# A change to a kernel

A Trainium2 kernel in Tile for eight cores. Each change is traced through the code before it is run; then its result is given, and at the end why.

## The inputs

From the reference program:

~~~python
D_MODEL = 1024
BATCH = 1
SEQ = 2048
DEPTH = 2
CTX_LEN = 256
GRID_W = 64
HG_HEADS = 4
HG_DK = 64
HG_DV = 64
HG_W = HG_HEADS * HG_DV
MLA_HEADS = 4
MLA_NOPE = 128
MLA_ROPE = 64
MLA_DV = 128
MLA_Q_RANK = 256
MLA_KV_RANK = 128
MLA_QK = MLA_NOPE + MLA_ROPE
MLA_W = MLA_HEADS * MLA_DV
MLA_SCALE = MLA_QK ** -0.5
GLA_HEADS = 4
GLA_DK = 32
GLA_DV = 64
GLA_GATE_RANK = 16
GLA_TAU = 16.0
GLA_W = GLA_HEADS * GLA_DV
MIX_W = HG_W + MLA_W + GLA_W
CHUNK = 64
Q_BLOCK = 128
ROPE_BASE = 10000.0
ROPE_FREQS = MLA_ROPE // 4
NORM_EPS = 1e-6
FORGET_MIN = 1e-6
DEEPNORM_ALPHA = (2 * DEPTH) ** 0.25
DEEPNORM_BETA = (8 * DEPTH) ** -0.25
IN_SPLITS = (HG_HEADS * HG_DK, HG_HEADS * HG_DK, HG_HEADS * HG_DK, HG_W, HG_W,
             MLA_Q_RANK, MLA_KV_RANK, MLA_ROPE, MLA_W,
             GLA_HEADS * GLA_DK, GLA_HEADS * GLA_DK, GLA_W, GLA_GATE_RANK, GLA_GATE_RANK, GLA_W)
IN_W = sum(IN_SPLITS)
kernel_name = "hymba_hgrn2_mla_gla_prefix_trunk"
F32 = jnp.float32
def setup_float32(seed: int = 0) -> dict:
    key = jax.random.key(0)
    ks = jax.random.split(key, 19)
    def nrm(k, shape, s):
        return jax.random.normal(k, shape, F32) * s
    D = D_MODEL
    return {
        "x": nrm(ks[0], (BATCH, SEQ, D), 1.0),
        "c": nrm(ks[1], (BATCH, D), 1.0),
        "ctx": nrm(ks[2], (BATCH, CTX_LEN, D), 1.0),
        "c_ctx": nrm(ks[3], (D,), 1.0),
        "w_mod": nrm(ks[4], (DEPTH, D, 3 * D), 0.5 * D ** -0.5),
        "b_mod": nrm(ks[5], (DEPTH, 3 * D), 0.02),
        "w_in": nrm(ks[6], (DEPTH, D, IN_W), D ** -0.5),
        "w_out": nrm(ks[7], (DEPTH, MIX_W, D), DEEPNORM_BETA * MIX_W ** -0.5),
        "ln_g": 1.0 + nrm(ks[8], (DEPTH, D), 0.02),
        "ln_b": nrm(ks[9], (DEPTH, D), 0.02),
        "hg_lb_logits": nrm(ks[10], (DEPTH, 2, HG_HEADS * HG_DK), 0.5),
        "hg_norm_g": 1.0 + nrm(ks[11], (DEPTH, HG_DV), 0.02),
        "mla_q_norm_g": 1.0 + nrm(ks[12], (DEPTH, MLA_Q_RANK), 0.02),
        "mla_kv_norm_g": 1.0 + nrm(ks[13], (DEPTH, MLA_KV_RANK), 0.02),
        "mla_w_uq": nrm(ks[14], (DEPTH, MLA_Q_RANK, MLA_HEADS * MLA_QK), MLA_Q_RANK ** -0.5),
        "mla_w_ukv": nrm(ks[15], (DEPTH, MLA_KV_RANK, MLA_HEADS * (MLA_NOPE + MLA_DV)),
                          MLA_KV_RANK ** -0.5),
        "gla_w_a2": nrm(ks[16], (DEPTH, 2, GLA_GATE_RANK, GLA_HEADS * GLA_DK),
                         GLA_GATE_RANK ** -0.5),
        "gla_b_a": nrm(ks[17], (DEPTH, 2, GLA_HEADS * GLA_DK), 0.1),
        "gla_norm_g": 1.0 + nrm(ks[18], (DEPTH, GLA_DV), 0.02),
    }
def setup_float32(seed=0):
    import zlib
    import numpy as np
    out = dict(_drawn_inputs(seed))
    spreads = {}
    factors = {'ctx': 8.0,
     'c_ctx': 8.0,
     'b_mod': 8.0,
     'hg_lb_logits': 8.0,
     'hg_norm_g': 8.0,
     'mla_q_norm_g': 8.0,
     'mla_kv_norm_g': 8.0,
     'mla_w_uq': 8.0,
     'mla_w_ukv': 3.131,
     'gla_w_a2': 6.224,
     'gla_b_a': 8.0,
     'gla_norm_g': 8.0}
    for name, (base, spread) in spreads.items():
        noise = np.random.default_rng([zlib.crc32(name.encode()), seed]).standard_normal(out[name].shape)
        drawn = base * np.exp(spread * noise) if base else spread * noise
        out[name] = __import__('jax').numpy.asarray(drawn.astype(out[name].dtype))
    for name, factor in factors.items():
        out[name] = (out[name] * factor).astype(out[name].dtype)
    return out
def setup_inputs():
    return {k: jnp.asarray(v).astype(jnp.bfloat16) for k, v in setup_float32(0).items()}
~~~

## The kernel

This version passes the check below. Parts that the changes do not touch are left out, as marked.

~~~python
import numpy as np
import concourse.bass as bass
import concourse.tile as tile
from concourse import mybir
from concourse.kernels.custom_comms.mesh import tile_mesh_allgather_device
DBG = None
F32, F16, BF16 = mybir.dt.float32, mybir.dt.float16, mybir.dt.bfloat16
U8 = mybir.dt.uint8
ACT = mybir.ActivationFunctionType
ALU = mybir.AluOpType
AX = mybir.AxisListType
N, NL, NC = 288, 256, 32
ALPHA = 4.0 ** 0.25
EPS = 1e-6
LOG_FMIN = float(np.log(1e-6))
SC_Q = (192.0 ** -0.5) / 32.0
GROUPS = [list(range(8))]
C_HQ, C_HF, C_HI, C_HG, C_CQ, C_CKV, C_KR, C_MG, C_GQ, C_GK, C_GV, C_GA, C_GG = (
    0, 256, 768, 1024, 1280, 1536, 1664, 1728, 2240, 2368, 2496, 2752, 2784)
def input_shard_spec():
    ax = ("core_a", "core_b", "hbm")
    return {"x": (None, ax, None), "ctx": (None, ax, None), "w_mod": (None, None, ax), "b_mod": (None, ax)}
# ... lines 23 to 47 left out
def kernel(tc, ins, outs):
    nc = tc.nc
    V, S, G, PE = nc.vector, nc.scalar, nc.gpsimd, nc.tensor
# ... lines 51 to 59 left out
    with contextlib.ExitStack() as es:
        P1 = es.enter_context(tc.sbuf_pool(name="p1", bufs=1))
        PW = es.enter_context(tc.sbuf_pool(name="pw", bufs=2))
        PX = es.enter_context(tc.sbuf_pool(name="px", bufs=1))
        PC = es.enter_context(tc.sbuf_pool(name="pc", bufs=5))
        PK = es.enter_context(tc.sbuf_pool(name="pk", bufs=7))
        DR = es.enter_context(tc.tile_pool(name="dr", bufs=1, space=bass.MemoryType.DRAM))
        PS = es.enter_context(tc.psum_pool(name="ps", bufs=1))
        def t1(shape, dt, tag):
            return P1.tile(shape, dt, tag=tag, name=tag)
        def tw(shape, dt, tag):
            return PW.tile(shape, dt, tag=tag, name=tag)
        def wk(shape=(128, N), dt=F32):
            return PK.tile(list(shape), dt, tag="w", name="w")
        gcount = [0]
        def pg(dt=F32, cols=512):
            gcount[0] += 1
            return PS.tile([128, cols], dt, tag="g%d" % (gcount[0] % 3), name="g%d" % (gcount[0] % 3))
        acount = [0]
        def pa(dt=F32, cols=512):
            acount[0] += 1
            return PS.tile([128, cols], dt, tag="a%d" % (acount[0] % 2), name="a%d" % (acount[0] % 2))
        scount = [0]
        def psS():
            scount[0] += 1
            return PS.tile([128, 512], F32, tag="s%d" % (scount[0] % 3), name="s%d" % (scount[0] % 3))
        def mm(o, l, r, st, sp):
            PE.matmul(o, lhsT=l, rhs=r, start=st, stop=sp, skip_group_check=True)
        S.preload_act_table_set("natural_log_exp_and_others")
        id32 = t1([128, 128], F32, "id32")
# ... lines 90 to 98 left out
        def stage(name, ap, n):
            row[name] = off[0]
            nc.scalar.dma_start(out=stg[off[0]:off[0] + n, :], in_=ap)
            off[0] += n
# ... lines 103 to 120 left out
        def wchunk(l, c0, M, src="w_in"):
            t = PC.tile([128, 8, 288], BF16, tag="wch", name="wch")
            nc.sync.dma_start(out=t[:, :, 0:M], in_=ins[src][l, :, c0:c0 + M].rearrange("(k p) f -> p k f", p=128))
            return t
# ... lines 125 to 139 left out
        def ones(v, tag):
            t = t1([128, 128], F32, tag)
            V.memset(t[:], v)
            return t
# ... lines 144 to 156 left out
        def pc(name, i=0):
            return prm[:, row[name] + i:row[name] + i + 1]
# ... lines 159 to 183 left out
        for l in range(2):
            for j in range(3):
                o = pm[:, l * 6 + j * 2:l * 6 + j * 2 + 2]
                for k in range(8):
                    for hi, s_ in enumerate((sch, scl)):
                        mm(o, wm[:, l, k, j * 128:(j + 1) * 128],
                           s_[:].rearrange("p (c k) -> p k c", c=2)[:, k, :], k == 0 and hi == 0, k == 7 and hi == 1)
        mpay = t1([128, 6, 2], F32, "mpay")
        V.tensor_tensor(mpay[:], pm[:, 0:12].rearrange("p (a c) -> p a c", c=2),
# ... lines 193 to 210 left out
        V.memset(epst[:], EPS)
        def rsqrt(o, ps, newton=False):
            n = ps.shape[1]
            S.activation(o, ps, ACT.Ln, bias=epst[:])
            S.activation(o, o, ACT.Exp, scale=-0.5)
            if newton:
                t = wk()
                V.tensor_mul(t[:, :n], o, o)
                V.scalar_tensor_tensor(t[:, :n], ps, EPS, t[:, :n], ALU.add, ALU.mult)
                V.tensor_scalar(t[:, :n], t[:, :n], -0.5, 1.5, ALU.mult, ALU.add)
                V.tensor_mul(o, o, t[:, :n])
        def bc8(ap, n=8):
            return ap.unsqueeze(1).to_broadcast([128, n, ap.shape[1]])
        def layer_norm(src, dst):
# ... lines 225 to 235 left out
            rstd = wk()
            rsqrt(rstd[:], ps[:, :N], True)
            V.tensor_tensor(dst[:], dst[:], bc8(rstd[:]), ALU.mult)
        def softplus_neg(o, z):
            S.activation(o, z, ACT.Exp, scale=-1.0)
            G.tensor_scalar(o, o, 1e30, 1.0, ALU.min, ALU.add)
            S.activation(o, o, ACT.Ln)
        for l in range(2):
            L0 = l == 0
            xsp = DR.tile([128, 8 * N], F32, tag="xsp%d" % l, name="xsp%d" % l)
            nc.scalar.dma_start(out=xsp[:, :], in_=xT[:].rearrange("p a n -> p (a n)"))
# ... lines 247 to 256 left out
            dump("hh%d" % l, hh[:].rearrange("p a b -> p (a b)"))
            def proj(wt_, o_, M, two):
                ps = pg()
                for k in range(8):
                    lt = wt_[:, k, o_:o_ + M]
                    if two:
                        mm(ps[:M, :N], lt, hh[:, k, :], k == 0, False)
                        mm(ps[:M, :N], lt, hl[:, k, :], False, k == 7)
                    else:
                        mm(ps[:M, :N], lt, hh[:, k, :], k == 0, k == 7)
                return ps
            kpay = t1([128, 3, N], F16, "kpay")
            wc = wchunk(l, C_CKV, 192)
            wuq = t1([128, 2, 768], BF16, "wuq")
            wukv = t1([128, 1024], BF16, "wukv")
            nc.scalar.dma_start(out=wuq[:], in_=ins["mla_w_uq"][l].rearrange("(k p) f -> p k f", p=128))
            nc.scalar.dma_start(out=wukv[:], in_=ins["mla_w_ukv"][l])
            zk = proj(wc, 0, 128, True)
            zks = wk()
            V.tensor_copy(zks[:], zk[:, :N])
            sqk = wk()
            S.activation(sqk[:], zks[:], ACT.Square)
            pk = pg()
            mm(pk[:, :N], on128[:], sqk[:], True, True)
            rk = wk()
            rsqrt(rk[:], pk[:, :N], True)
            V.tensor_mul(zks[:], zks[:], rk[:])
            V.tensor_copy(kpay[:, 0, :], zks[:])
            V.tensor_sub(kpay[:, 1, :], zks[:], kpay[:, 0, :])
            wkr = t1([128, 8, 128], BF16, "wkr")
            sv = wc[:, :, 128:192]
            V.tensor_copy(wkr[:, :, 0:64], sv)
            for a in range(2):
                for b in range(2):
                    V.tensor_copy(wkr[:, :, 64 + a * 32 + b * 16:64 + a * 32 + b * 16 + 16],
                                  sv[:, :, a * 32 + (1 - b) * 16:a * 32 + (1 - b) * 16 + 16])
            def rope(ps, dst_hi, dst_lo, dup=None):
                ta = wk([64, N])
                tb = wk([64, N])
                V.tensor_mul(ta[:], ps[0:64, :N], cs[0:64, :])
                V.tensor_mul(tb[:], ps[64:128, :N], cs[64:128, :])
                V.tensor_add(ta[:], ta[:], tb[:])
                return ta
            zr = proj(wkr, 0, 128, True)
            kr = rope(zr, None, None)
            V.tensor_copy(kpay[0:64, 2, :], kr[:])
            V.tensor_sub(kpay[64:128, 2, :], kr[:], kpay[0:64, 2, :])
            kall = t1([128, 8, 3 * N], F16, "kall")
            tile_mesh_allgather_device(tc, kall[:], kpay[:].rearrange("p a n -> p (a n)"), "R p f -> S p R f", replica_groups=GROUPS, stream="k")
            dump("kpay%d" % l, kpay[:].rearrange("p a n -> p (a n)"))
            q3 = t1([128, 3, N], F16, "q3")
            k6 = t1([128, 6, N], F16, "k6")
            g6 = t1([128, 6, N], F32, "g6")
            def silu_to(o, ps, gain=None):
                e = wk()
                softplus_neg(e[:], ps[:, :N])
                S.activation(e[:], e[:], ACT.Exp, scale=-1.0)
                if gain is None:
                    V.tensor_mul(o, ps[:, :N], e[:])
                else:
                    V.scalar_tensor_tensor(o, ps[:, :N], gain, e[:], ALU.mult, ALU.mult)
            for d in range(2):
                wc = wchunk(l, C_HF + d * 256, 256)
                for p in range(2):
                    z = proj(wc, p * 128, 128, L0)
                    e = wk()
                    softplus_neg(e[:], z[:, :N])
                    gi = d * 3 + p
                    if L0:
                        V.tensor_scalar(g6[:, gi, :], e[:], -1.0, LOG_FMIN, ALU.mult, ALU.max)
                        S.activation(e[:], e[:], ACT.Exp, scale=-1.0)
                        V.tensor_scalar(k6[:, gi, :], e[:], -1.0, 1.0, ALU.mult, ALU.add)
                    else:
                        S.activation(e[:], e[:], ACT.Exp, scale=-1.0)
                        ci = d * 2 + p
                        V.tensor_scalar(k6[:, gi, :], e[:], noml[:, ci:ci + 1], oml[:, ci:ci + 1], ALU.mult, ALU.add)
                        V.tensor_scalar(e[:], e[:], oml[:, ci:ci + 1], lbt[:, ci:ci + 1], ALU.mult, ALU.add)
                        V.tensor_scalar(e[:], e[:], 1e-6, None, ALU.max)
                        S.activation(g6[:, gi, :], e[:], ACT.Ln)
            sg = t1([128, 4, N], F16, "sg")
            wc = wchunk(l, C_GA, 288)
            z = proj(wc, 0, 32, L0)
            gah = wk([32, N], F16)
            gal = wk([32, N], F16)
            S.copy(gah[:], z[0:32, :N])
            V.tensor_sub(gal[:], z[0:32, :N], gah[:])
            for d in range(2):
                u = pg()
                mm(u[:, :N], wa2[:, l, d, :], gah[:], True, False)
                mm(u[:, :N], wa2[:, l, d, :], gal[:], False, True)
                ba = pc("ba", l * 2 + d)
                au = wk()
                S.activation(au[:], u[:, :N], ACT.Abs, bias=ba)
                S.activation(au[:], au[:], ACT.Exp, scale=-1.0)
                S.activation(au[:], au[:], ACT.Ln, bias=1.0)
                gi = d * 3 + 2
                V.tensor_scalar(g6[:, gi, :], u[:, :N], ba, 0.0, ALU.add, ALU.min)
                V.tensor_sub(g6[:, gi, :], g6[:, gi, :], au[:])
                V.tensor_scalar(g6[:, gi, :], g6[:, gi, :], 1.0 / 16.0, -20.0, ALU.mult, ALU.max)
            for p in range(2):
                z = proj(wc, 32 + p * 128, 128, L0)
                silu_to(sg[:, 2 + p, :], z, pc("gn", l))
            wc = wchunk(l, C_GQ, 256)
            z = proj(wc, 128, 128, L0)
            S.copy(k6[:, 2, :], z[:, :N])
            S.copy(k6[:, 5, :], z[:, :N])
            z = proj(wc, 0, 128, L0)
            S.mul(q3[:, 2, :], z[:, :N], 32.0 ** -0.5)
            wc = wchunk(l, C_HQ, 256)
            for p in range(2):
                z = proj(wc, p * 128, 128, L0)
                silu_to(q3[:, p, :], z)
            v = t1([128, 3, 512], F16, "v")
            wvs = [wchunk(l, C_HI, 256), wchunk(l, C_GV, 256)]
            for t in range(3):
                M = 128 if t < 2 else 32
                ps = pg()
                for hf, (c0, o0) in enumerate(((C_HI, 0), (C_GV, 256))):
                    for k in range(8):
                        lo_ = hl[:, k, t * 128:t * 128 + M]
                        hi_ = hh[:, k, t * 128:t * 128 + M]
                        mm(ps[:M, o0:o0 + 256], hi_, wvs[hf][:, k, 0:256], k == 0, (k == 7) and not L0)
                        if L0:
                            mm(ps[:M, o0:o0 + 256], lo_, wvs[hf][:, k, 0:256], False, k == 7)
                S.copy(v[:M, t, :], ps[:M, :])
            wukT = t1([128, 4, 128], BF16, "wukT")
            pt = pg(BF16, 1024)
            for h in range(4):
                PE.transpose(pt[:, h * 128:(h + 1) * 128], wukv[:, h * 256:h * 256 + 128], idb[:])
            V.tensor_copy(wukT[:].rearrange("p h d -> p (h d)"), pt[:, 0:512])
            wqr = t1([128, 2, 4, 128], BF16, "wqr")
            for k in range(2):
                sv = wuq[:, k].rearrange("p (h e) -> p h e", h=4)[:, :, 128:192]
                V.tensor_copy(wqr[:, k, :, 0:64], sv)
                for a in range(2):
                    for b in range(2):
                        V.tensor_copy(wqr[:, k, :, 64 + a * 32 + b * 16:64 + a * 32 + b * 16 + 16],
                                      sv[:, :, a * 32 + (1 - b) * 16:a * 32 + (1 - b) * 16 + 16])
            wc = wchunk(l, C_CQ, 256)
            zq = [None, None]
            pq = pg()
            for j in range(2):
                z = proj(wc, j * 128, 128, True)
                zq[j] = wk()
                V.tensor_copy(zq[j][:], z[:, :N])
                sqq = wk()
                S.activation(sqq[:], zq[j][:], ACT.Square)
                mm(pq[:, :N], on256[:], sqq[:], j == 0, j == 1)
            rq = wk()
            rsqrt(rq[:], pq[:, :N])
            qn = t1([128, 2, 2, N], F16, "qn")
            for j in range(2):
                V.scalar_tensor_tensor(zq[j][:], zq[j][:], pc("qg", l * 2 + j), rq[:], ALU.mult, ALU.mult)
                V.tensor_scalar(zq[j][:], zq[j][:], SC_Q, None, ALU.mult)
                S.copy(qn[:, 0, j, :], zq[j][:])
                V.tensor_sub(qn[:, 1, j, :], zq[j][:], qn[:, 0, j, :])
            qa = t1([128, 2, 1152], F16, "qa")
            qr = t1([128, 2, 1152], F16, "qr")
            V.memset(qr[64:128, 1, :], 0.0)
            def put(dst, h, src, eng_copy):
                eng_copy(dst[:, h * 256:(h + 1) * 256], src[:, 0:NL])
                eng_copy(dst[:, 1024 + h * 32:1024 + (h + 1) * 32], src[:, NL:N])
            for h in range(4):
                ps = pg()
                for k in range(2):
                    for x_ in range(2):
                        mm(ps[:, :N], wuq[:, k, h * 192:h * 192 + 128], qn[:, x_, k, :], k == 0 and x_ == 0, k == 1 and x_ == 1)
                nh = wk([128, N], F16)
                nl = wk([128, N], F16)
                S.copy(nh[:], ps[:, :N])
                V.tensor_sub(nl[:], ps[:, :N], nh[:])
                ps = pg()
                mm(ps[:, :N], wukT[:, h, :], nh[:], True, False)
                mm(ps[:, :N], wukT[:, h, :], nl[:], False, True)
                qt = wk()
                V.tensor_scalar(qt[:], ps[:, :N], pc("kg", l), None, ALU.mult)
                put(qa[:, 0], h, qt, lambda o, i: S.copy(o, i))
                for (a, b, c_, d_) in ((h * 256, (h + 1) * 256, 0, NL), (1024 + h * 32, 1024 + (h + 1) * 32, NL, N)):
                    V.tensor_sub(qa[:, 1, a:b], qt[:, c_:d_], qa[:, 0, a:b])
                ps = pg()
                for k in range(2):
                    for x_ in range(2):
                        mm(ps[:, :N], wqr[:, k, h, :], qn[:, x_, k, :], k == 0 and x_ == 0, k == 1 and x_ == 1)
                qq = rope(ps, None, None)
                for (a, b, c_, d_) in ((h * 256, (h + 1) * 256, 0, NL), (1024 + h * 32, 1024 + (h + 1) * 32, NL, N)):
                    V.tensor_copy(qr[0:64, 0, a:b], qq[:, c_:d_])
                    V.tensor_copy(qr[64:128, 0, a:b], qq[:, c_:d_])
                    V.tensor_sub(qr[0:64, 1, a:b], qq[:, c_:d_], qr[0:64, 0, a:b])
            dump("qa%d" % l, qa[:].rearrange("p a n -> p (a n)"))
            wc = wchunk(l, C_HG, 256)
            for p in range(2):
                z = proj(wc, p * 128, 128, L0)
                silu_to(sg[:, p, :], z, pc("hn", l))
            mg = t1([128, 4, N], F32, "mg")
            for p2 in range(2):
                wc = wchunk(l, C_MG + p2 * 256, 256)
                for p in range(2):
                    z = proj(wc, p * 128, 128, L0)
                    silu_to(mg[:, p2 * 2 + p, :], z)
            pre = t1([128, 6, N], F32, "pre")
            msg = t1([128, 6, N], F32, "ex")
            G.memset(msg[:], 1.0)
            G.memset(msg[:, :, 0:1], 0.0)
            G.memset(msg[:, :, NL:NL + 1], 0.0)
            V.tensor_tensor_scan(pre[:].rearrange("p g n -> p (g n)"), msg[:].rearrange("p g n -> p (g n)"),
                                 g6[:].rearrange("p g n -> p (g n)"), 0.0, ALU.mult, ALU.add)
            tot = t1([128, 6, 2], F32, "tot")
            V.tensor_copy(tot[:, :, 0:1], pre[:, :, NL - 1:NL])
            V.tensor_copy(tot[:, :, 1:2], pre[:, :, N - 1:N])
            V.tensor_sub(pre[:, 3:6, :], g6[:, 3:6, :], pre[:, 3:6, :])
            cbw = pre[:, 3:6, :]
            dump("pre%d" % l, pre[:].rearrange("p a n -> p (a n)"))
            dump("k6%d" % l, k6[:].rearrange("p a n -> p (a n)"))
            dump("q3%d" % l, q3[:].rearrange("p a n -> p (a n)"))
            dump("v%d" % l, v[:, 0:2].rearrange("p a n -> p (a n)"))
            B = [pre[:, 0:3, :], cbw]
            kd = [k6[:, 0:3, :], k6[:, 3:6, :]]
            ed = t1([128, 6, N], F32, "ex")
            for (a, b) in ((0, NL), (NL, N)):
                V.tensor_tensor(ed[:, 0:3, a:b], pre[:, 0:3, b - 1:b].to_broadcast([128, 3, b - a]), pre[:, 0:3, a:b], ALU.subtract)
            V.tensor_scalar(ed[:, 3:6, :], cbw, -1.0, None, ALU.mult)
            S.activation(ed[:], ed[:], ACT.Exp)
            kdec = t1([128, 6, N], F16, "kqdec")
            V.tensor_mul(kdec[:], ed[:], k6[:])
            kdT = t1([128, 3, 768], F16, "kdT")
            for t in range(3):
                M = 128 if t < 2 else 32
                pt = pg(F16, 1024)
                for g in range(6):
                    PE.transpose(pt[:M, g * 128:(g + 1) * 128], kdec[:, g, t * 128:t * 128 + M], idh[:])
                S.copy(kdT[:M, t, :], pt[:M, 0:768])
            upay = t1([128, 396], mybir.dt.int32, "upay")
            ubt = upay[:, 384:396].bitcast(F32)
            us = upay[:, 0:384].bitcast(F16).rearrange("p (s g v) -> p s g v", s=2, g=6)
            for s in range(2):
                ph = pg()
                pl = pg()
                for d in range(2):
                    for g in range(3):
                        gi = d * 3 + g
                        for ti, t in enumerate((0, 1) if s == 0 else (2,)):
                            M = 128 if t < 2 else 32
                            st, sp = ti == 0, s == 1 or ti == 1
                            if g < 2:
                                mm(ph[:, (d * 2 + g) * 128:(d * 2 + g + 1) * 128], kdT[:M, t, gi * 128:(gi + 1) * 128], v[:M, t, g * 128:(g + 1) * 128], st, sp)
                            else:
                                mm(pl[:, d * 256:(d + 1) * 256], kdT[:M, t, gi * 128:(gi + 1) * 128], v[:M, t, 256:512], st, sp)
                for a in range(2):
                    for d in range(2):
                        V.tensor_copy(us[64 * a:64 * a + 64, s, d * 3:d * 3 + 2, :],
                                      ph[64 * a:64 * a + 64, :].rearrange("p (d g c) -> p d g c", d=2, g=2)[:, d, :, 64 * a:64 * a + 64])
                for a in range(4):
                    V.tensor_copy(us[32 * a:32 * a + 32, s, 2::3, :],
                                  pl[32 * a:32 * a + 32, :].rearrange("p (d c) -> p d c", d=2)[:, :, 64 * a:64 * a + 64])
                V.tensor_copy(ubt[:, s * 6:s * 6 + 6].unsqueeze(2), tot[:, :, s:s + 1])
            uall = t1([128, 8, 396], mybir.dt.int32, "uall")
            tile_mesh_allgather_device(tc, uall[:], upay[:], "R p f -> S p R f", replica_groups=GROUPS, stream="u")
# ... lines 514 to 528 left out
            HD = [(0, 2), (2, 4), (4, 8)]
            def halves(ap, h, n):
                vw = ap[:, :, 0:n].rearrange("p g (b w) -> p g b w", w=2 * h)
                return vw[:, :, :, 0:h], vw[:, :, :, h:2 * h]
# ... lines 533 to 536 left out
            for h in [128, 64, 32, 16, 8]:
# ... lines 538 to 552 left out
                for d in range(2):
                    q_ = PW.tile([128, 8, N], F16, tag="qb", name="qb")
                    k_ = PW.tile([128, 3, N], F16, tag="kb", name="kb")
# ... lines 556 to 570 left out
                    if h == 128:
                        for hf in range(2):
                            ps = pg()
                            for g in ((0, 1) if hf == 0 else (2,)):
                                e0, e1 = HD[g]
                                jc, ic = (0, 128) if d == 0 else (128, 0)
                                mm(ps[:, (e0 % 4) * 128:(e0 % 4) * 128 + (e1 - e0) * 128].rearrange("p (e n) -> p e n", n=128),
                                   k_[:, g, jc:jc + 128], q_[:, e0:e1, ic:ic + 128], True, True)
                            S.copy(s128[:, d, hf * 4:hf * 4 + 4, :], ps[:].rearrange("p (e n) -> p e n", n=128))
                if h in (64, 32):
                    for t in range(2):
                        ps = pg()
                        for d in range(2):
                            for b in range(64 // h):
                                for g in range(3):
# ... lines 586 to 589 left out
                                    mm(ps[r_:r_ + h, e0 * h:e1 * h].rearrange("p (e n) -> p e n", n=h),
                                       kb[d][:, g, c0 + jo:c0 + jo + h], qb[d][:, e0:e1, c0 + io:c0 + io + h], True, True)
                        for r_ in range(0, 128, h):
                            i0 = r_ ^ h
                            S.copy(sf[r_:r_ + h, t, :, i0:i0 + h], ps[r_:r_ + h, 0:8 * h].rearrange("p (e n) -> p e n", n=h))
                if h <= 16:
                    for part in range(2):
                        ps = pg()
                        for t in (range(2) if part == 0 else (0,)):
                            for qq_ in (range(4) if part == 0 else (0,)):
                                c0 = t * 128 + qq_ * 32 if part == 0 else NL
                                for d in range(2):
                                    for g in range(3):
# ... lines 603 to 605 left out
                                        io = h if d == 0 else 0
                                        mm(o[:, :, :, io:io + h], kb[d][:, g, c0:c0 + 32], i_[:, :, :, io:io + h], True, True)
                        w = 512 if part == 0 else 256
                        np_ = 128 if part == 0 else 32
# ... lines 610 to 617 left out
            for d in range(2):
# ... lines 619 to 626 left out
                for part in range(2):
# ... lines 628 to 630 left out
                    for t in (range(2) if part == 0 else (2,)):
                        qd = PW.tile([128, 8, 128], F32, tag="qb", name="qd")
# ... lines 633 to 637 left out
                        for qq_ in (range(4) if part == 0 else (0,)):
                            c0 = t * 128 + qq_ * 32
                            o0 = (t % 2) * 256
                            for g in range(3):
                                e0, e1 = HD[g]
                                mm(ps[32 * qq_:32 * qq_ + 32, o0 + e0 * 32:o0 + e1 * 32].rearrange("p (e i) -> p e i", i=32),
                                   kd8[:, g, c0:c0 + 32], qd[:, e0:e1, qq_ * 32:qq_ * 32 + 32], True, True)
                    mb = mk[:np_, d, :].unsqueeze(1).to_broadcast([np_, w // 32, 32])
                    v3 = lambda a: a[:np_, 0:w].rearrange("p (a b) -> p a b", b=32)
# ... lines 647 to 661 left out
            def rows(e):
                return (e // 2, 64 * (e % 2), 64) if e < 4 else (2, 32 * (e - 4), 32)
            ol = t1([128, 4, N], F32, "g6")
            for ft in range(4):
                ps = pg()
                for a in range(2):
# ... lines 668 to 670 left out
                    for t in range(2):
                        mm(o[:, t * 128:(t + 1) * 128], ve(t), sf[:, t, e, :], True, False)
                        mm(o[:, t * 128:(t + 1) * 128], ve(1 - t), s128[:, 1 - t, e, :], False, True)
                    mm(o[:, NL:N], ve(2, 0, 32), sfc[:, e, :], True, True)
                S.copy(ol[:, ft, :], ps[:, :N])
            dump("ol%d" % l, ol[:].rearrange("p a n -> p (a n)"))
# ... lines 677 to 679 left out
            V.tensor_mul(bm[:, :, 8:16], bv(0), mt[:, :, 8:16])
            V.tensor_mul(bm[:, :, 16:24], bv(1), mt[:, :, 16:24])
            inc = t1([128, 6, 24], F32, "inc")
            V.tensor_tensor_scan(inc[:].rearrange("p g n -> p (g n)"), msg24[:].rearrange("p g n -> p (g n)"),
                                 bm[:].rearrange("p g n -> p (g n)"), 0.0, ALU.mult, ALU.add)
            wt = t1([128, 6, 24], F32, "wt")
            for s in range(3):
                c0 = 8 * s
                V.tensor_tensor(wt[:, 0:3, c0:c0 + 8], inc[:, 0:3, c0 + 7:c0 + 8].to_broadcast([128, 3, 8]), inc[:, 0:3, c0:c0 + 8], ALU.subtract)
            V.tensor_sub(wt[:, 3:6, :], inc[:, 3:6, :], bm[:, 3:6, :])
            V.tensor_tensor(wt[:, :, 0:8], wt[:, :, 0:8], inc[:, :, 15:16].to_broadcast([128, 6, 8]), ALU.add)
            S.activation(wt[:], wt[:], ACT.Exp)
            V.tensor_mul(wt[:], wt[:], mt[:])
            sin = t1([128, 2, 384], F16, "sin")
            acct = t1([128, 3, 384], F32, "ex")
            acc, tmp = acct[:, 0:2], acct[:, 2]
            for s, lst in ((0, [(1, r, r) for r in range(8)] + [(0, r, 8 + r) for r in range(8)]), (1, [(1, r, 16 + r) for r in range(8)])):
                if s == 1 and not L0:
                    continue
                for n_, (sg_, r, wi_) in enumerate(lst):
                    src = uall[:, r, sg_ * 192:(sg_ + 1) * 192].bitcast(F16).rearrange("p (g v) -> p g v", g=6)
                    wv = wt[:, :, wi_:wi_ + 1].to_broadcast([128, 6, 64])
                    dst = acc[:, s] if n_ == 0 else tmp
                    V.tensor_tensor(dst.rearrange("p (g v) -> p g v", g=6), src, wv, ALU.mult)
                    if n_:
                        V.tensor_add(acc[:, s], acc[:, s], tmp)
                V.tensor_copy(sin[:, s, :], acc[:, s])
            yh = t1([128, 8, N], F16, "yh")
            yl = t1([128, 8, N], F16, "hl")
            def put_y(i, src, n0, n1):
                S.copy(yh[:, i, n0:n1], src)
                if L0:
                    V.tensor_sub(yl[:, i, n0:n1], src, yh[:, i, n0:n1])
            for ft in range(4):
                ps = pg()
                for a in range(2):
                    e = ft * 2 + a
                    g, r_, K = rows(e)
                    for s, (n0, n1) in enumerate(((0, NL), (NL, N))):
                        if s == 1 and not L0:
                            continue
                        for d in range(2):
                            gi = d * 3 + g
                            mm(ps[64 * a:64 * a + 64, n0:n1], sin[r_:r_ + K, s, gi * 64:(gi + 1) * 64], qdec[r_:r_ + K, gi, n0:n1], d == 0, d == 1)
                ne = N if L0 else NL
                V.tensor_add(ol[:, ft, :ne], ol[:, ft, :ne], ps[:, :ne])
                osq = wk()
                S.activation(osq[:, :ne], ol[:, ft, :ne], ACT.Square)
                pn = pg()
                mm(pn[:, :ne], onblk[:], osq[:, :ne], True, True)
                ro = wk()
                rsqrt(ro[:, :ne], pn[:, :ne])
                V.tensor_mul(ol[:, ft, :ne], ol[:, ft, :ne], ro[:, :ne])
                V.tensor_mul(ol[:, ft, :ne], ol[:, ft, :ne], sg[:, ft, :ne])
                put_y(ft if ft < 2 else ft + 4, ol[:, ft, :ne], 0, ne)
            dump("yrec%d" % l, yh[:, 0:2, 0:NL])
            vt = t1([128, 18, 2, 128], F16, "slotA")
            for kt in range(18):
                pt = pa(F16, 1024)
                for x_ in range(2 if L0 else 1):
                    if kt < 16:
                        src = kall[:, kt // 2, x_ * N + (kt % 2) * 128:x_ * N + (kt % 2) * 128 + 128]
                    else:
                        a = 4 * (kt - 16)
                        src = kall[:, a:a + 4, x_ * N + NL:x_ * N + N]
                        if True:
                            kc = tw([128, 4, 32], F16, "kc")
                            V.tensor_copy(kc[:], src)
                            src = kc[:].rearrange("p a b -> p (a b)")
                    PE.transpose(pt[:, x_ * 128:(x_ + 1) * 128], src, idh[:])
                w = 256 if L0 else 128
                S.copy(vt[:, kt].rearrange("p x d -> p (x d)")[:, 0:w], pt[:, 0:w])
            def keys(c, x_):
                if c < 4:
                    return kall[:, 2 * c:2 * c + 2, x_ * N:x_ * N + NL], 512
                return kall[:, :, x_ * N + NL:x_ * N + N], 256
            units = [(h, t) for h in range(4) for t in range(2)] + ([(4, 0)] if L0 else [])
            for (h, t) in units:
                q0 = h * 256 + t * 128
                chunks = range(5) if h < 4 else [4]
                cs_ = slice(0, 5) if h < 4 else slice(4, 5)
                nk = len(chunks)
                nm = tw([128, 8], F32, "nm")
                lsum = tw([128, 8], F32, "lsum")
                pr = PX.tile([128, 2304], F16, tag="pr", name="pr")
                for c in chunks:
                    ps = psS()
                    passes = [(qa[:, 0], 0), (qa[:, 1], 0), (qa[:, 0], 1), (qr[:, 0], 2), (qr[:, 1], 2)]
                    for i_, (qs, x_) in enumerate(passes):
                        rh, w = keys(c, x_)
                        o = ps[:, :w].rearrange("p (a b) -> p a b", a=rh.shape[1])
                        mm(o, qs[:, q0:q0 + 128], rh, i_ == 0, i_ == 4)
                    V.tensor_reduce(nm[:, c:c + 1], ps[:, :w], AX.X, ALU.max)
                    V.tensor_scalar(nm[:, c:c + 1], nm[:, c:c + 1], -32.0, None, ALU.mult)
                    S.activation(pr[:, c * 512:c * 512 + w], ps[:, :w], ACT.Exp, bias=nm[:, c:c + 1], scale=32.0, accum_out=lsum[:, c:c + 1])
                mn = tw([128, 1], F32, "mn")
                V.tensor_reduce(mn[:], nm[:, cs_], AX.X, ALU.min)
                wc_ = tw([128, 8], F32, "wcs")
                S.activation(wc_[:, cs_], nm[:, cs_], ACT.Exp, bias=mn[:], scale=-1.0)
                V.tensor_mul(lsum[:, cs_], lsum[:, cs_], wc_[:, cs_])
                rl = tw([128, 1], F32, "rl")
                V.tensor_reduce(rl[:], lsum[:, cs_], AX.X, ALU.add)
                V.reciprocal(rl[:], rl[:])
                V.tensor_scalar(wc_[:, cs_], wc_[:, cs_], rl[:], None, ALU.mult)
                dg = tw([128, 5, 128], F16, "dg")
                G.tensor_tensor(dg[:, cs_, :], idh[:].unsqueeze(1).to_broadcast([128, nk, 128]),
                                wc_[:, cs_].unsqueeze(2).to_broadcast([128, nk, 128]), ALU.mult)
                ptT = PX.tile([128, 18, 128], F16, tag="ptT", name="ptT")
                kts = list(range(18)) if h < 4 else [16, 17]
                for b0 in range(0, len(kts), 4):
                    pt = pa()
                    ks_ = kts[b0:b0 + 4]
                    for i_, kt in enumerate(ks_):
                        mm(pt[:, i_ * 128:(i_ + 1) * 128], pr[:, kt * 128:(kt + 1) * 128], dg[:, kt // 4, :], True, True)
                    S.copy(ptT[:, ks_[0]:ks_[0] + len(ks_), :],
                           pt[:, 0:128 * len(ks_)].rearrange("p (a b) -> p a b", b=128))
                po = pa()
                first = True
                for kt in kts:
                    for x_ in range(2 if L0 else 1):
                        mm(po[:, :128], vt[:, kt, x_, :], ptT[:, kt, :], first, kt == kts[-1] and (x_ == 1 or not L0))
                        first = False
                oh = tw([128, 128], F16, "oh")
                olo = tw([128, 128], F16, "olo")
                S.activation(oh[:], po[:, :128], ACT.Copy, scale=kg16[:, l:l + 1])
                if L0:
                    V.scalar_tensor_tensor(olo[:], po[:, :128], kg16[:, l:l + 1], oh[:], ALU.mult, ALU.subtract)
                pv = pa()
                for hh_ in ([h] if h < 4 else range(4)):
                    a, b = (0, 128) if h < 4 else (hh_ * 32, hh_ * 32 + 32)
                    n0, n1 = (t * 128, t * 128 + 128) if h < 4 else (NL, N)
                    wv_ = wukv[:, hh_ * 256 + 128:hh_ * 256 + 256]
                    mm(pv[:, a:b], wv_, oh[:, a:b], True, not L0)
                    if L0:
                        mm(pv[:, a:b], wv_, olo[:, a:b], False, True)
                yt = tw([128, 128], F32, "yt")
                for hh_ in ([h] if h < 4 else range(4)):
                    a, b = (0, 128) if h < 4 else (hh_ * 32, hh_ * 32 + 32)
                    n0, n1 = (t * 128, t * 128 + 128) if h < 4 else (NL, N)
                    V.scalar_tensor_tensor(yt[:, a:b], pv[:, a:b], 16.0, mg[:, hh_, n0:n1], ALU.mult, ALU.mult)
                    put_y(2 + hh_, yt[:, a:b], n0, n1)
            dump("ymla%d" % l, yh[:, 2:6, 0:NL])
            ne = N if L0 else NL
            xrl = t1([128, 8, N], F32, "slotB")
            nc.scalar.dma_start(out=xrl[:].rearrange("p a n -> p (a n)"), in_=xsp[:, :])
            rr = t1([128, 8, N], F32, "slotA")
            if not L0:
                V.memset(rr[:, :, NL:N], 0.0)
            for b in range(8):
                if b % 2 == 0:
                    wc = wchunk(l, b * 128, 256, "w_out")
                ps = pg()
                for k in range(8):
                    mm(ps[:, :ne], wc[:, k, (b % 2) * 128:(b % 2) * 128 + 128], yh[:, k, :ne], k == 0, k == 7 and not L0)
                    if L0:
                        mm(ps[:, :ne], wc[:, k, (b % 2) * 128:(b % 2) * 128 + 128], yl[:, k, :ne], False, k == 7)
                for c, (n0, n1) in enumerate(((0, NL), (NL, N))):
                    if c == 1 and not L0:
                        continue
                    V.tensor_scalar(rr[:, b, n0:n1], ps[:, n0:n1], mod[:, l, c, 16 + b:17 + b], None, ALU.mult)
                V.scalar_tensor_tensor(rr[:, b, :ne], xrl[:, b, :ne], ALPHA, rr[:, b, :ne], ALU.mult, ALU.add)
            layer_norm(rr, rr)
            xT = rr
            for b in range(8):
                V.tensor_scalar(xT[:, b, :], rr[:, b, :], pc("lg", l * 8 + b), pc("lb", l * 8 + b), ALU.mult, ALU.add)
            dump("xT%d" % l, xT[:].rearrange("p a n -> p (a n)"))
        fin = t1([128, 2, 1024], BF16, "g6")
        for t in range(2):
            for bh in range(2):
                ps = pg()
                for b in range(4):
                    PE.transpose(ps[:, b * 128:(b + 1) * 128], xT[:, bh * 4 + b, t * 128:(t + 1) * 128], id32[:])
                V.tensor_copy(fin[:, t, bh * 512:(bh + 1) * 512], ps[:])
                fall = t1([128, 8, 512], BF16, "kall" if bh else "slotB")
                tile_mesh_allgather_device(tc, fall[:], fin[:, t, bh * 512:(bh + 1) * 512], "R p f -> S p R f",
                                           replica_groups=GROUPS, stream="o")
                for q in range(2):
                    (nc.sync if q else nc.scalar).dma_start(
                        out=out[0, :, :].rearrange("(r t p) d -> t p r d", t=2, p=128)[t, :, 4 * q:4 * q + 4, bh * 512:(bh + 1) * 512],
                        in_=fall[:, 4 * q:4 * q + 4, :])
~~~

## The check

Each version is built for the chip and then run in the instruction-level simulator with its race detector on. The run must end, and the outputs must be finite and agree with the reference within bounds. A version can fail by a data race, a semaphore race, a deadlock, NaN or inf, wrong values, a read of memory that it has not written, or a refusal by the build. The simulator fills memory that was never written with NaN and refuses most reads of bytes that still belong to an earlier tile. Tile gives a tile its slot at its first write; tiles of one tag take their slots in the order in which the code first writes them, while other ready work may be reordered; a deadlock over slots is found when the kernel is built.

## Change 1, to the kernel above

~~~diff
--- before.py
+++ after.py
@@ -318,7 +318,7 @@
             for d in range(2):
                 wc = wchunk(l, C_HF + d * 256, 256)
                 for p in range(2):
-                    z = proj(wc, p * 128, 128, L0)
+                    z = proj(wc, p * 128, 128, False)
                     e = wk()
                     softplus_neg(e[:], z[:, :N])
                     gi = d * 3 + p
@@ -335,7 +335,7 @@
                         S.activation(g6[:, gi, :], e[:], ACT.Ln)
             sg = t1([128, 4, N], F16, "sg")
             wc = wchunk(l, C_GA, 288)
-            z = proj(wc, 0, 32, L0)
+            z = proj(wc, 0, 32, False)
             gah = wk([32, N], F16)
             gal = wk([32, N], F16)
             S.copy(gah[:], z[0:32, :N])
@@ -354,17 +354,17 @@
                 V.tensor_sub(g6[:, gi, :], g6[:, gi, :], au[:])
                 V.tensor_scalar(g6[:, gi, :], g6[:, gi, :], 1.0 / 16.0, -20.0, ALU.mult, ALU.max)
             for p in range(2):
-                z = proj(wc, 32 + p * 128, 128, L0)
+                z = proj(wc, 32 + p * 128, 128, False)
                 silu_to(sg[:, 2 + p, :], z, pc("gn", l))
             wc = wchunk(l, C_GQ, 256)
-            z = proj(wc, 128, 128, L0)
+            z = proj(wc, 128, 128, False)
             S.copy(k6[:, 2, :], z[:, :N])
             S.copy(k6[:, 5, :], z[:, :N])
-            z = proj(wc, 0, 128, L0)
+            z = proj(wc, 0, 128, False)
             S.mul(q3[:, 2, :], z[:, :N], 32.0 ** -0.5)
             wc = wchunk(l, C_HQ, 256)
             for p in range(2):
-                z = proj(wc, p * 128, 128, L0)
+                z = proj(wc, p * 128, 128, False)
                 silu_to(q3[:, p, :], z)
             v = t1([128, 3, 512], F16, "v")
             wvs = [wchunk(l, C_HI, 256), wchunk(l, C_GV, 256)]
@@ -375,8 +375,8 @@
                     for k in range(8):
                         lo_ = hl[:, k, t * 128:t * 128 + M]
                         hi_ = hh[:, k, t * 128:t * 128 + M]
-                        mm(ps[:M, o0:o0 + 256], hi_, wvs[hf][:, k, 0:256], k == 0, (k == 7) and not L0)
-                        if L0:
+                        mm(ps[:M, o0:o0 + 256], hi_, wvs[hf][:, k, 0:256], k == 0, (k == 7))
+                        if False:
                             mm(ps[:M, o0:o0 + 256], lo_, wvs[hf][:, k, 0:256], False, k == 7)
                 S.copy(v[:M, t, :], ps[:M, :])
             wukT = t1([128, 4, 128], BF16, "wukT")
@@ -445,13 +445,13 @@
             dump("qa%d" % l, qa[:].rearrange("p a n -> p (a n)"))
             wc = wchunk(l, C_HG, 256)
             for p in range(2):
-                z = proj(wc, p * 128, 128, L0)
+                z = proj(wc, p * 128, 128, False)
                 silu_to(sg[:, p, :], z, pc("hn", l))
             mg = t1([128, 4, N], F32, "mg")
             for p2 in range(2):
                 wc = wchunk(l, C_MG + p2 * 256, 256)
                 for p in range(2):
-                    z = proj(wc, p * 128, 128, L0)
+                    z = proj(wc, p * 128, 128, False)
                     silu_to(mg[:, p2 * 2 + p, :], z)
             pre = t1([128, 6, N], F32, "pre")
             msg = t1([128, 6, N], F32, "ex")
@@ -736,7 +736,7 @@
             vt = t1([128, 18, 2, 128], F16, "slotA")
             for kt in range(18):
                 pt = pa(F16, 1024)
-                for x_ in range(2 if L0 else 1):
+                for x_ in range(1):
                     if kt < 16:
                         src = kall[:, kt // 2, x_ * N + (kt % 2) * 128:x_ * N + (kt % 2) * 128 + 128]
                     else:
@@ -747,7 +747,7 @@
                             V.tensor_copy(kc[:], src)
                             src = kc[:].rearrange("p a b -> p (a b)")
                     PE.transpose(pt[:, x_ * 128:(x_ + 1) * 128], src, idh[:])
-                w = 256 if L0 else 128
+                w = 128
                 S.copy(vt[:, kt].rearrange("p x d -> p (x d)")[:, 0:w], pt[:, 0:w])
             def keys(c, x_):
                 if c < 4:
@@ -796,8 +796,8 @@
                 po = pa()
                 first = True
                 for kt in kts:
-                    for x_ in range(2 if L0 else 1):
-                        mm(po[:, :128], vt[:, kt, x_, :], ptT[:, kt, :], first, kt == kts[-1] and (x_ == 1 or not L0))
+                    for x_ in range(1):
+                        mm(po[:, :128], vt[:, kt, x_, :], ptT[:, kt, :], first, kt == kts[-1] and True)
                         first = False
                 oh = tw([128, 128], F16, "oh")
                 olo = tw([128, 128], F16, "olo")
~~~

### Trace

1. The diff, in order.
 - HG forget projection: `proj(wc, p * 128, 128, L0)` gets `False`; wch slot, pg bank, hh only.
 - GA projection (32 rows): same; feeds gah/gal.
 - GLA gate sg[2:4], GK (k6[2], k6[5]), GQ (q3[2]), HQ (q3[0:2]): same.
 - v: stop flag becomes `(k == 7)`, the `lo_` matmul sits under `if False`; one pg bank, columns 0:256 and 256:512.
 - HG output gate sg[0:2] and MLA gate mg: same `False`.
 - vt: transposes and copy only for x_=0, w=128; tag slotA, pa banks, kc in pool pw.
 - po: loop over x_=0 only, stop at `kt == kts[-1] and True`.
 In layer 1 L0 is False already, so every edited expression keeps its old value there. Only layer 0 changes.

2. Is a PSUM group left without start or stop in proj? With two=False: `mm(ps[:M, :N], lt, hh[:, k, :], k == 0, k == 7)`. Trip k=0 start, k=3 neither, k=7 stop. All 288 columns are written at k=0 and added to after. Closed by that line.

3. The v bank: hf=0 runs k=0 (start) to k=7 (stop) on 0:256, then hf=1 starts on 256:512 of the same bank. The Trainium skill says a first matmul clears the bank's written bits but not its data; group 0 has finished by then, so nothing adds to 0:256 later. For t=2, M=32, rows 0:32 are written and `S.copy(v[:M, t, :], ps[:M, :])` reads just those. The 512 columns are all written. No stale read.

4. hl: does any reader or slot order break? zk, zr and the CQ projections still call proj with True, so hl is written and read in layer 0. `yl = t1([128, 8, N], F16, "hl")` takes that tag at its first write in put_y, after the last code-order hl reader (the CQ projections, now that v no longer reads it). Fewer readers only loosen the release. No cycle arises.

5. vt: the tile is [128, 18, 2, 128]; the copy `[:, 0:w]` with w=128 writes [:, kt, 0, :] for kt=0..17. Reading: `vt[:, kt, x_, :]` with x_=0. kt=0, 9, 17 each read bytes that were copied. The half x_=1 stays unwritten, and no printed line reads it. rr on tag slotA is a later tile that writes its own bytes: in layer 0, n0:n1 covers 0:256 and 256:288 for every b. No uninitialised read.

6. pt in this loop: one 128-column transpose is written and `pt[:, 0:w]` reads the same 128. kc is allocated once for kt=16 and once for kt=17; pool pw has two buffers. kall x_=1 still feeds `(qa[:, 0], 1)` in the logits through keys, so the gathered low part is still used there.

7. po: for kts of 18, first=True at kt=0, stop at kt=17; for h=4, kts=[16,17], start at 16 and stop at 17. `first = False` follows the single matmul. olo is still made under `if L0` from po and oh, and `mm(pv[:, a:b], wv_, olo[:, a:b], False, True)` still ends the pv group opened with stop `not L0`=False. Consistent.

8. Builds, spaces, races: no tile is added or enlarged, no engine or operand changes, and removed instructions take only their own dependencies with them. Ordering by semaphores comes from Tile. wvs still holds two wch tiles of five. Nothing here can fail by A-to-E mechanics such as a deadlock, and the smaller sums stay finite.

9. hh is evidently the bf16-rounded half of the normalised input, with hl the remainder (the code that builds them is left out; the matmuls and names show the pairing). bf16 keeps 8 significant bits: relative error up to 2^-8 = 0.004, some 0.001 to 0.002 rms. A 1024-term projection with random errors has about the same relative error, 0.001 to 0.0017. Before, with hl, it was near 2^-16. This now enters q3, k6, g6, v, sg and mg, so all of layer 0's branch except the q/kv latents and the rope key `kr`.

10. How much of layer 0's output is that? The MLA output carries kv norm gain 8 and w_ukv factor 3.131, about 25, times mg; the recurrent outputs carry norm gain 8 times sg. Through w_out (about 0.5 x 1/32 per weight over 1024 inputs) and a modulation gate of some tenths, the branch is of order 1 to 2, comparable with ALPHA·x = 1.41·x. After layer_norm the state thus has a relative error near 0.001. The dropped fp16 low half of vt adds only about 2^-12, a smaller part.

11. Is an error of 0.001 harmless downstream? Test with layer 1's logits. q: normalised latent times gain 8 times w_uq factor 8, std about 64. k nope: gain 8 times 3.131, about 25. Dot over 128: 64·25·11.3 = 18000; times 192^-0.5 gives std about 1300. Softmax over 2304 keys is then nearly an argmax, with a typical gap between first and second of about 1300/3.9, roughly 330.

12. An error of 0.001 to 0.0015 on both q and k moves a logit by about 1300·0.0015·1.4, some 2 to 3 units. Rows whose top gap is under a few units, about 1 in 100 of the (token, head) pairs, change their winner or its weight at order one. Each such row replaces a 128-wide value of magnitude 25 by an unrelated one. Relative L2 on the MLA part is then about sqrt(0.01·2) = 0.14 at worst, and some hundredths on the output; single elements are off by order one.

13. Does the kernel guard layer 1 against this? Layer 1 still spends two passes on CKV, KR and CQ, and five logit passes, but these represent the incoming xT faithfully, error included. Nothing removes the error made in layer 0. The former code kept low parts under L0 for exactly the tensors edited, while layer 1, with no later softmax, went without. The old residual was not zero: kqdec, qb and kb are fp16 and leave about 2^-12 in the recurrent part, so the edit raises the layer-0 error several fold, most of all in mg, which gates the largest term. The numeric bound of the check is not printed, so a loose one remains possible.

14. Weighing: structure, space, ordering and written bytes close (riskiest access vt[:, kt, 0, :], closed by the w=128 copy). The one open fault is numeric: bf16-only layer-0 gates and values, amplified by a near-argmax softmax in layer 1. The forecast is finite but wrong values, with a moderate chance that the bounds absorb it.

Verdict before the run: it gives wrong values (chance of passing: 29 in 100).

### Result

The version passed the check.

## Why change 1 passed

A near version read memory that it had not written, or went out of bounds:

~~~text
concourse.bass_interp.WorkerFailure: Worker process crashed during simulation: 2 (exit code 1), 3 (exit code 1), 4 (exit code 1), 5 (exit code 1), 6 (exit code 1), 8 (exit code 1)
Worker 2 raised RuntimeError: Attempt to read data for psum tensor a1_1795 (id: 89) accessed memory that's partially uninitialized
(The other workers' errors are in this exception's `raised`, and on stderr.)
~~~

From that version to this one:

~~~diff
--- before.py
+++ after.py
@@ -748,5 +748,5 @@
                             src = kc[:].rearrange("p a b -> p (a b)")
                     PE.transpose(pt[:, x_ * 128:(x_ + 1) * 128], src, idh[:])
-                w = 256 if L0 else 128
+                w = 128
                 S.copy(vt[:, kt].rearrange("p x d -> p (x d)")[:, 0:w], pt[:, 0:w])
             def keys(c, x_):
~~~

The place most easily broken is the `vt` build. With `for x_ in range(1):` the one `PE.transpose(pt[:, x_ * 128:(x_ + 1) * 128], src, idh[:])` writes columns 0 to 127 of the bank, so columns 128 to 255 of that `pa` tile get no data. The line that keeps the read inside what was written is `w = 128`, used by `S.copy(vt[:, kt].rearrange("p x d -> p (x d)")[:, 0:w], pt[:, 0:w])`.

The near version kept `w = 256 if L0 else 128`. In layer 0 its copy read 256 columns of a tile with 128 written, and the message says so: psum tensor `a1_1795`, an `a1` tile from `pa`, "partially uninitialized". The differing line is the only one between the two, so the tie is close. The rule comes from the check's statement, which fails a read of memory that the version has not written, and the message reports such a read.

Downstream, `vt[:, kt, x_, :]` is read only at x_=0, and the `po` group opens at the first `kt` and stops at `kts[-1]`. In the edited projections, `k == 0` starts and `k == 7` stops each group.

On value, the pass shows that dropping the low parts of the activations behind the layer-0 gates, recurrent queries, keys and values, and of the latents used as values, stays within the check's bounds. The logit side kept its two-pass `zk`, `zr`, CQ and five logit passes.

On a chip. No chip run of this version is shown, and a pass in the simulator leaves that open.

The trace in hindsight. Step 12 carried the wrong forecast. It turned a guessed 0.001 state error into "about 1 in 100" changed winners and "0.14 at worst", and step 14 forecast wrong values, although step 13 conceded that the bound is not printed. The 0.001 came from step 9, which called `hh` "evidently" bf16 although the lines that build it are left out. The high and low pairs whose types are printed (such as `kpay`, `qn`, `gah` and `gal`, `yh` and `yl`) are F16, and `yl` takes the tag `hl` as F16, so the printed code points at least as much to fp16 and a smaller error. Step 10's "of order 1 to 2" and step 11's logit spread of about 1300 were also estimates from random-weight sizes, none of them run. Swapped winners on a few rows were then treated as enough to exceed an unknown bound.

What the printed code did show is that layer 1 already uses one pass for these same projections, and that `setup_inputs` casts every input to bfloat16. Neither fixes layer 0's tolerance, so the code supported doubt more than a forecast of failure.

Step 8's "A-to-E mechanics" uses letters that the document does not define, and its "no engine or operand changes" is false: the copy into `vt` narrows from 256 to 128 columns in layer 0. Step 13's "exactly the tensors edited" is false too, since `olo` and `yl` are also low parts kept under `L0` and were not edited. Step 4 reaches a true conclusion by a wrong reason: `v` comes before the CQ projections in the code, and CQ became the last reader of `hl` because the HG and MLA gate projections after it no longer read it. Steps 2, 3 and 5 to 7 hold; steps 5 and 6 close the `vt` risk correctly, step 6 by matching `pt[:, 0:w]` to the one transpose.

To carry over. When a loop that fills a PSUM tile is shortened, check that the copy out of that tile is narrowed to the same columns. When low-order passes are dropped, do not forecast wrong values from an estimated error alone if the bound is not printed.
